# A change to a kernel

A Trainium2 kernel in Tile. Each change is traced through the code before it is run; then its result is given, and at the end why.

## The inputs

From the reference program:

~~~python
D_MODEL = 1024
BATCH = 1
SEQ = 1024
DEPTH = 1
DEC_BATCH = 8
DEC_SEQ = 8
PAST_LEN = 8192
PAGE_SIZE = 128
MIX_WIDTH = D_MODEL
W_A = MIX_WIDTH // 4
W_B = MIX_WIDTH // 4
W_C = MIX_WIDTH // 4
W_D = MIX_WIDTH - W_A - W_B - W_C
CONV_W = 4
RG_HEADS = 4
RG_HD = W_A // RG_HEADS
RG_C = 8.0
SSD_HEAD_DIM = 64
SSD_HEADS = W_B // SSD_HEAD_DIM
SSD_GROUPS = 2
SSD_STATE = 64
SSD_CHUNK = 64
SSD_BC = SSD_GROUPS * SSD_STATE
SSD_CONV_CH = W_B + 2 * SSD_BC
GDN_HEAD_DIM = 64
GDN_HEADS = W_C // GDN_HEAD_DIM
GDN_CHUNK = 64
GDN_CONV_CH = 3 * W_C
S5_GROUP = 16
S5_GROUPS = W_D // S5_GROUP
S5_STATE = 64
ALPHA = (2.0 * DEPTH) ** 0.25
BETA_OUT = (8.0 * DEPTH) ** -0.25
IN_SPLITS = (W_A, W_A,
             SSD_CONV_CH, SSD_HEADS, W_B,
             GDN_CONV_CH, GDN_HEADS, GDN_HEADS, W_C,
             W_D, W_D)
IN_COLS = sum(IN_SPLITS)
kernel_name = "hybrid_rglru_ssd_gdn_s5_step"
F32 = jnp.float32
_first_inputs = setup_inputs
_narrow_inputs = setup_inputs
~~~

The reference program's inputs, by name, type and shape:

~~~text
x_prompt: float32 [1, 1024, 1024]
x_sample: float32 [8, 8, 1024]
cache_rglru_conv: float32 [1, 8, 3, 256]
state_rglru: float32 [1, 8, 256]
cache_ssd_conv: float32 [1, 8, 3, 512]
state_ssd: float32 [1, 8, 4, 64, 64]
cache_gdn_conv: float32 [1, 8, 3, 768]
state_gdn: float32 [1, 8, 4, 64, 64]
state_s5_re: float32 [1, 8, 16, 64]
state_s5_im: float32 [1, 8, 16, 64]
w_in: float32 [1, 1024, 2828]
w_out: float32 [1, 1024, 1024]
ln_g: float32 [1, 1024]
ln_b: float32 [1, 1024]
rg_conv_w: float32 [1, 4, 256]
rg_conv_b: float32 [1, 256]
rg_gate_a_w: float32 [1, 4, 64, 64]
rg_gate_a_b: float32 [1, 256]
rg_gate_x_w: float32 [1, 4, 64, 64]
rg_gate_x_b: float32 [1, 256]
rg_lambda: float32 [1, 256]
ssd_conv_w: float32 [1, 4, 512]
ssd_conv_b: float32 [1, 512]
ssd_dt_bias: float32 [1, 4]
ssd_a_log: float32 [1, 4]
ssd_d: float32 [1, 4]
ssd_norm_w: float32 [1, 256]
gdn_conv_w: float32 [1, 4, 768]
gdn_conv_b: float32 [1, 768]
gdn_dt_bias: float32 [1, 4]
gdn_a_log: float32 [1, 4]
gdn_norm_w: float32 [1, 64]
s5_lambda_re: float32 [1, 16, 64]
s5_lambda_im: float32 [1, 16, 64]
s5_log_dt: float32 [1, 16]
s5_b_re: float32 [1, 16, 64, 16]
s5_b_im: float32 [1, 16, 64, 16]
s5_c_re: float32 [1, 16, 16, 64]
s5_c_im: float32 [1, 16, 16, 64]
s5_d: float32 [1, 256]
s5_glu_w: float32 [1, 256, 256]
s5_glu_b: float32 [1, 256]
~~~

## The kernel

This version passes the check below. Parts that the changes do not touch are left out, as marked.

~~~python
import math
from contextlib import ExitStack
import concourse.bass as bass
import concourse.tile as tile
from concourse import mybir
from concourse._compat import with_exitstack
F32 = mybir.dt.float32
F32R = mybir.dt.float32r
F16 = mybir.dt.float16
BF = mybir.dt.bfloat16
I32 = mybir.dt.int32
AF = mybir.ActivationFunctionType
OP = mybir.AluOpType
AX = mybir.AxisListType.X
PS = bass.MemoryType.PSUM
DR = bass.MemoryType.DRAM
P = 128
NP = 1024
NS = 64
T = NP + NS
CL = NP + 88
SW = CL + 3
NB = 8
ALPHA = 2.0 ** 0.25
BLOCKS = ((0, 320), (320, 704), (704, 1088))
C_AX, C_AG, C_XBC, C_DT, C_BG, C_QKV, C_BD, C_CG, C_DU, C_DG = (
# ... lines 27 to 32 left out
def hybrid_step(ctx, tc, I, O, dbg=None):
    nc = tc.nc
    mm = nc.tensor.matmul
    tr = nc.tensor.transpose
    act = nc.scalar.activation
    V = nc.vector
    G = nc.gpsimd
    tt, ts, stt = V.tensor_tensor, V.tensor_scalar, V.scalar_tensor_tensor
# ... lines 41 to 53 stand in the diff
        uid[0] += 1
        return f"{s}_{uid[0]}"
    def const(shape, dt=F32, name="c"):
        n = nm(name)
        return con.tile(shape, dt, name=n, tag=n)
    def strip(pool, dt=F32, name="s"):
        return pool.tile([P, SW], dt, name=nm(name), tag="s")
    def tmp(name="t", dt=F32):
        return bp.tile([P, 256], dt, name=nm(name), tag="t")
    def tmp2(name="u", dt=F32):
# ... lines 64 to 72 stand in the diff
    def bc(ap, n):
        return ap.unsqueeze(2).to_broadcast([ap.shape[0], ap.shape[1], n])
# ... lines 75 to 78 left out
    def load_x(i, x):
        n = NS if i == 0 else P
# ... lines 81 to 102 stand in the diff
        return his, los
# ... lines 104 to 109 left out
    xh = xp.tile([P, 8, T], F32R, name="xh", tag="xh")
    xl = xp.tile([P, 8, T], F32R, name="xl", tag="xl")
    for i in range(9):
        x, n = load_x(i, strip(cs, name="x"))
        c0 = 0 if i == 0 else NS + P * (i - 1)
        for q in range(2):
            px = bank("px")
# ... lines 117 to 170 left out
    at = [0]
# ... lines 172 to 175 left out
    for key, k in (("gdn_conv_w", 6), ("ssd_conv_w", 4)):
        add_rows(key, I[key].rearrange("j (t c) -> (j t) c", c=P), 4 * k)
    for key, k in (("gdn_conv_b", 6), ("ssd_conv_b", 4), ("rg_gate_a_b", 2), ("rg_gate_x_b", 2), ("s5_glu_b", 2)):
# ... lines 179 to 185 left out
    for key in ("rg_conv_b", "rg_lambda", "ssd_norm_w"):
# ... lines 187 to 193 left out
    def col(key, i):
        return pcol[:, rows[key] + i:rows[key] + i + 1]
    hv = const([P, 20], F32, "hv")
    for i, key in enumerate(("ssd_dt_bias", "gdn_dt_bias", "ssd_a_log", "gdn_a_log", "ssd_d")):
# ... lines 198 to 202 left out
    order = [("cache_gdn_conv", i) for i in range(6)] + [("cache_ssd_conv", i) for i in range(4)] + [
        ("cache_rglru_conv", i) for i in range(2)]
    for q in range(3):
        ct = tmp("cc")
        for j in range(4):
            key, i = order[4 * q + j]
            G.dma_start(ct[24 * j:24 * j + 24, :P], I[key].rearrange("b r (t c) -> t (b r) c", c=P)[i])
        pc = bank("pc")
        tr(pc[:, :96], ct[:96, :P], idf[:96, :96])
        V.tensor_copy(ccol[:, q], pc[:, :96])
# ... lines 213 to 228 stand in the diff
        if flip[0]:
            act(dst, src, AF.Copy)
        else:
            V.tensor_copy(dst, src)
    def gemm_strip(c0, key, i, pool):
        s = strip(pool, name="z")
        G.memset(s[:, 0:3], 0.0)
        G.tensor_copy(seqs(s[:, 1027:SW])[:, :, 0:3], cached(key, i))
        def evac(a, b, o):
            if a == 0:
                copy_out(seqs(s[:, 1027:SW])[:, :, 3:11], toks(o[:, :NS]))
# ... lines 240 to 246 stand in the diff
        act(acc[:, :CL], s[:, :CL], AF.Identity, bias=col(bkey, i), scale=col(wkey, i))
        for j in range(1, 4):
            stt(acc[:, :CL], s[:, j:j + CL], col(wkey, j * nt + i), acc[:, :CL], OP.mult, OP.add)
        return acc
    def keep_tail(s, dst):
        G.tensor_copy(dst[:, 0:3], s[:, 1024:1027])
        G.tensor_copy(dst[:, 3:27].rearrange("p (b e) -> p b e", e=3), seqs(s[:, 1027:SW])[:, :, 8:11])
    def silu_compact(s, acc):
        a0, s0 = seqs(acc[:, NP:CL])[:, :, 3:11], toks(s[:, 0:NS])
        act(s0, a0, AF.Tanh)
        act(s[:, NS:T], acc[:, :NP], AF.Tanh)
        stt(s0, s0, 1.0, a0, OP.add, OP.mult)
        stt(s[:, NS:T], s[:, NS:T], 1.0, acc[:, :NP], OP.add, OP.mult)
    def new_tails():
        return tmp("tails")[:, :162].rearrange("p (t e) -> p t e", e=27)
    def store_tails(gt, nt, oi):
        t = 0
        while t < nt:
            n = min(4, nt - t)
            pt = bank("pt")
            for j in range(n):
                tr(pt[:27, j * P:(j + 1) * P], gt[:, t + j], idf)
            o = tmp2("tl")
            copy_out(o[:27, :n * P], pt[:27, :n * P])
            nc.sync.dma_start(O[oi][0, 0, :, t * P:(t + n) * P], o[0:3, :n * P])
            nc.sync.dma_start(O[oi + 8][0].rearrange("b r c -> (b r) c")[:, t * P:(t + n) * P], o[3:27, :n * P])
            t += n
    def softplus(x, n):
        nx = small([P, n], name="nx")
# ... lines 276 to 280 left out
        ts(nx, x, 0.0, None, op0=OP.max)
# ... lines 282 to 292 left out
    def exp_fine(o, x, n):
        magic = 1.5 * 2.0 ** 23
        xc = small([P, n], name="xc")
# ... lines 296 to 322 left out
            tt(o if i == 3 else y, y, b, OP.mult)
# ... lines 324 to 330 stand in the diff
            o = ps[:, :268]
            for k in range(8):
                mm(o, xh[:, k, c0:c0 + P], whi[k], start=(k == 0), stop=False)
                mm(o, xl[:, k, c0:c0 + P], whi[k], start=False, stop=False)
                mm(o, xh[:, k, c0:c0 + P], wlo[k], start=False, stop=(k == 7))
            t = tmp("bg")
            act(t, o[:, 4:260], AF.Tanh, scale=0.5)
            stt(t, t, 1.0, o[:, 4:260], OP.add, OP.mult)
# ... lines 339 to 341 left out
    def decays(x, bias, na):
# ... lines 343 to 350 left out
        ps = bank("ac")
# ... lines 352 to 355 left out
        ac = const([P, 9, 4], F32, "ac")
        acf = ac.rearrange("p a b -> p (a b)")
        V.tensor_copy(acf, ps[:, 0:36])
        nac = const([P, 9, 4], F32, "nac")
# ... lines 360 to 366 left out
        tt(ed.rearrange("p a b -> p (a b)"), ps[:, 40:76], nacf, OP.add)
        act(ed, ed, AF.Exp)
        return dt, ac, nac, ea, el, ed
# ... lines 370 to 372 left out
    ud_d = [dr.tile([P, 8, 136], F32, name=f"dud{i}", tag=f"dud{i}") for i in range(2)]
    yd_d = [dr.tile([P, 8, 136], F32, name=f"ydd{i}", tag=f"ydd{i}") for i in range(2)]
    zd_d = [dr.tile([P, T], F32, name=f"zdd{i}", tag=f"zdd{i}") for i in range(2)]
    def s5(dp):
# ... lines 377 to 383 stand in the diff
            kw = dict(zip("abc", sh))
            for j, (u, v, op) in enumerate((((a[0], b[0]), (a[1], b[1]), OP.add if conj else OP.subtract),
                                            ((a[0], b[1]), (a[1], b[0]), OP.subtract if conj else OP.add))):
                x, y = (dt_("cm")[:, :n].rearrange(d, **kw) for _ in range(2))
# ... lines 388 to 390 left out
        pk = bank("s5p")
        for j, key in enumerate(("s5_lambda_re", "s5_lambda_im")):
# ... lines 393 to 407 left out
        for j, key in enumerate(("s5_b_re", "s5_b_im")):
# ... lines 409 to 481 left out
        sq = small([P, 2, 8], name="sq")
# ... lines 483 to 491 left out
        for j, key in enumerate(("s5_c_re", "s5_c_im")):
# ... lines 493 to 508 left out
        for j, key in enumerate(("state_s5_re", "state_s5_im")):
# ... lines 510 to 516 left out
        def sums(hf):
# ... lines 518 to 523 left out
            lg = strip(dp, name="lg")[:, :1024].rearrange("p (r q m) -> p r q m", r=2, q=4)
# ... lines 525 to 537 left out
        def lags(hf):
            tz = strip(dp, name="tz")[:, :1024].rearrange("p (g t i) -> p g t i", g=8, t=8)
            for tp in range(2):
                pt = bank("tz")
# ... lines 542 to 546 left out
        def outs(hf):
            q0 = 4 * hf
            lo = strip(dp, name="lo")[:, :1024].rearrange("p (r q t i) -> p r q t i", r=2, q=4, t=8)
# ... lines 550 to 552 left out
            for j, (u, v) in enumerate((((pa[0], ce[0]), (pa[1], ce[1])), ((pa[0], ce[2]), (pa[1], ce[0])))):
# ... lines 554 to 556 left out
                G.tensor_tensor(lo[:, j], x, y, OP.subtract)
            return lo.rearrange("p r q t i -> p r q (t i)")
        def table(hf):
            q0 = 4 * hf
            tab = strip(dp, name="tab")[:, :1024].rearrange("p (r q c) -> p r q c", r=2, q=4)
            for j in range(2):
                G.tensor_copy(tab[:, j, :, 0], u8[:, j, q0:q0 + 4])
            s = 1
            while s < P:
                cmul(tuple(tab[:, j, :, s:2 * s] for j in range(2)), tuple(tab[:, j, :, 0:s] for j in range(2)),
# ... lines 567 to 583 stand in the diff
                pv = bank("G")[:, :272].rearrange("p (r c) -> p r c", r=2)
                for r_ in range(2):
                    for g in range(2):
                        mm(pv[g * 64:(g + 1) * 64, r_], lg[:, r_, q, g * 64:(g + 1) * 64], U[:, 2 * q + g], start=True, stop=True)
                act(g_[:, :, q], pv, AF.Copy)
            gp = g_[:, :, :, 8:]
            gd = strip(dp, name="gd")[:, :1024].rearrange("p (r q c) -> p r q c", r=2, q=4)
            cmul((gd[:, 0], gd[:, 1]), tab, (gp[:, 0], gp[:, 1]), [4, P], V, G, conj=True)
            for q in range(4):
                for r_ in range(2):
                    V.tensor_tensor_scan(gd[:, r_, q], mag8[:, q0 + q:q0 + q + 1].to_broadcast([P, P]), gd[:, r_, q], 0.0, OP.mult, OP.add)
            H = strip(dp, name="H")[:, :1096].rearrange("p (r q c) -> p r q c", r=2, q=4)
            V.memset(H[:, :, :, 8:9], 0.0)
            for r_ in range(2):
                G.tensor_copy(H[:, r_, :, 0:8], hin[:, r_].rearrange("p (b q) -> p q b", q=8)[:, q0:q0 + 4])
            cmul((H[:, 0, :, 9:], H[:, 1, :, 9:]), tab, (gd[:, 0], gd[:, 1]), [4, P], V, G)
            for r_ in range(2):
                G.tensor_copy(sf[:, r_, 64 + q0:64 + q0 + 4], H[:, r_, :, 136])
            a8 = tuple(bc(pw[:, r_, 8, q0:q0 + 4], 8) for r_ in range(2))
            hs = dt_("hs")[:, :64].rearrange("p (r q b) -> p r q b", r=2, q=4)
            cmul((hs[:, 0], hs[:, 1]), a8, (H[:, 0, :, 0:8], H[:, 1, :, 0:8]), [4, 8])
            for r_ in range(2):
                tt(sf[:, r_, 0:64].rearrange("p (b q) -> p q b", q=8)[:, q0:q0 + 4], hs[:, r_], g_[:, r_, :, 0:8], OP.add)
            ys = strip(dp, name="ys")[:, :T].rearrange("p (g c) -> p g c", g=8)
            tzf = tz.rearrange("p g t i -> p g (t i)")
            ysv = ys.rearrange("p (q g) c -> p g q c", g=2)
            for q in range(0, 4, 2):
                for g2 in range(2):
                    sl = slice(g2 * 64, (g2 + 1) * 64)
                    pv = bank("y")[:, :272].rearrange("p (q c) -> p q c", q=2)
                    for j in range(2):
                        g = 2 * (q + j) + g2
                        mm(pv[:, j], tzf[:, g], U[:, g], start=True, stop=False)
                        mm(pv[:, j], lo[sl, 0, q + j], H[sl, 0, q + j, 0:136], start=False, stop=False)
                        mm(pv[:, j], lo[sl, 1, q + j], H[sl, 1, q + j, 0:136], start=False, stop=True)
                    act(ysv[:, g2, q:q + 2], pv, AF.Gelu)
            nc.sync.dma_start(yd_d[hf], ys)
            yt = strip(dp, name="yt")[:, :T].rearrange("p (t c) -> p t c", t=8)
# ... lines 622 to 640 stand in the diff
        o = tmp("sfo")
        V.tensor_copy(o[:72], pt[:72, :256])
# ... lines 643 to 647 left out
        yts = (y0, y1)
        for f in range(2):
            s = strip(dp, name="sg")
            for a, b in BLOCKS:
                pb = bank("glu")
                for k in range(2):
                    mm(pb[:, :b - a], glu[:, k, f * P:(f + 1) * P], yts[k][:, a:b], start=(k == 0), stop=(k == 1))
# ... lines 655 to 669 stand in the diff
    def h4(z):
# ... lines 671 to 677 stand in the diff
        dt, ac, nac, ea, el, ed = decays(raw[:, :, 8:12], hv[:, 4:8], nega[:, 4:8])
# ... lines 679 to 683 left out
        def norms(tiles):
            ps = bank("ssq")
            pv = ps[:, :36].rearrange("p (c h) -> p c h", h=4)
            for hp, s in enumerate(tiles):
                z = strip(cc, name="sq")
                act(z[:, :T], s[:, :T], AF.Square)
                for ti in range(9):
                    c0, n = chunk_cols(ti)
# ... lines 692 to 705 left out
        V.memset(S, 0.0)
# ... lines 707 to 713 stand in the diff
                tr(pk[:n, (2 + hp) * P:(3 + hp) * P], v[hp][:, c], idf)
            kh = r1("kh", "kh", 1)
# ... lines 716 to 743 stand in the diff
            nb = n // 64
            ah = f16("ah", "ah", 512, 2).rearrange("p (h t) -> p h t", h=4)
            al = f16("al", "ah2", 512, 2).rearrange("p (h t) -> p h t", h=4)
            V.tensor_copy(ah[:n, :, :n], A[:n, :, :n])
            G.tensor_tensor(al[:n, :, :n], A[:n, :, :n], ah[:n, :, :n], OP.subtract)
            def blocks():
                for b in range(nb):
                    yield slice(b * 64, b * 64 + 64)
# ... lines 752 to 761 stand in the diff
                t_ = pk(f16("T", "T", 256, 2))
                tt(t_[:n], pt[:n], lev[:n, l].unsqueeze(1).to_broadcast([n, 4, 64]), OP.mult)
                if l == 0:
                    mm(px[:n].rearrange("p (a t) -> p a t", t=64), idh[:n, :n], idq.to_broadcast([n, 8, 64]), start=True, stop=False, skip_group_check=True)
                pX, pY = pk(px[:, :256]), pk(px[:, 256:])
                for h in range(4):
                    for s in blocks():
                        mm(pX[s, h], idp[s] if Y is None else Y[s, h], t_[s, h], start=False, stop=False, skip_group_check=True)
# ... lines 770 to 786 stand in the diff
                    mm(pF[s, h], E[s, h], Y[s, h], start=True, stop=True)
            Yf = wk.tile([P, 4, P], F32, name=nm("Yf"), tag="py", bufs=4)
            lo, hi = slice(0, 64), slice(64, P)
            if nb == 2:
                for h in range(4):
# ... lines 792 to 801 stand in the diff
                act(x1[hi], pT_[hi], AF.Copy, scale=-1.0)
                for h in range(4):
# ... lines 804 to 809 stand in the diff
            vt, kd, Pm, Y = d["vt"], d["kd"], d["P"], d["Y"]
            first = ti == 1
            R = vt
            if not first:
                if ti == 0:
                    KS = [h4(bank("ks")[:n, :256]) for _ in range(2)]
                    ks = lambda h: KS[h % 2][:, h // 2]
                    qs = lambda h: KS[h % 2][:, 2 + h // 2]
                    S0s = strip(up, name="S0")[:, :1024].rearrange("p (z b v) -> p z b v", z=2, b=8)
# ... lines 819 to 841 left out
                R = r1("R")
                for h in range(4):
                    stt(h4(R)[:n, h], ks(h), nea[:n, ti, h:h + 1], h4(vt)[:n, h], OP.mult, OP.add)
# ... lines 845 to 855 stand in the diff
                    e = r1("elx")[:NS, :P]
# ... lines 857 to 860 left out
                    ps = bank("dS")
                    for hh in range(2):
                        h = 2 * hp + hh
                        wm = wk.tile([P, 4, P], F32, name=nm("wm"), tag="g", bufs=3).rearrange("p h t -> p (h t)").rearrange("p (b v) -> p b v", b=8)
                        tt(wm[:NS], h4(W)[:NS, h].unsqueeze(1).to_broadcast([NS, 8, 64]), bc(selq, 64), OP.mult)
                        mm(ps[hh * 64:hh * 64 + 64], kd[:NS, h * 64:(h + 1) * 64], wm[:NS].rearrange("p b v -> p (b v)"), start=True, stop=True)
                    G.tensor_tensor(S0[hp], S0[hp], bc(els, 64), OP.mult)
                    tt(S0[hp], S0[hp], ps.rearrange("p (b v) -> p b v", b=8), OP.add)
                    nc.sync.dma_start(O[15][0].rearrange("b (z hh) k v -> z (hh k) b v", hh=2)[hp], S0[hp])
            else:
                ps = bank("dS")
                for hp in range(2):
                    mm(ps[:, hp * P:(hp + 1) * P], kd[:, hp * P:(hp + 1) * P], W[:, hp * P:(hp + 1) * P], start=True, stop=True)
                for hp in range(2):
                    for hh in range(2):
# ... lines 876 to 881 stand in the diff
            o = r1("o")
            if first:
# ... lines 884 to 890 stand in the diff
            tt(m_[:n], m_[:n], rq2[:n, ti], OP.mult)
            ts(m_[:n], m_[:n], eps6, None, op0=OP.add)
# ... lines 893 to 919 stand in the diff
        drow = const([P, 4, 64], F32, "drow")
# ... lines 921 to 926 left out
        def chunk(ti):
            c0, n = chunk_cols(ti)
            c = slice(c0, c0 + n)
            px = bank("xt")
# ... lines 931 to 945 stand in the diff
                mm(pcb[g][:n, :n], BT[sl, c], CT[sl, c], start=True, stop=True)
# ... lines 947 to 952 stand in the diff
            y = r1("y")
            G.tensor_tensor(h4(y)[:n], h4(xt)[:n], drow[:n], OP.mult)
            tt(y[:n], py[:n, :256], y[:n], OP.add)
            if ti == 0:
                st = strip(up, name="st0")[:, :1024].rearrange("p (g b n) -> p g b n", g=2, b=8)
                for g in range(2):
                    nc.sync.dma_start(st[:, g], I["state_ssd"].rearrange("b (g hh) p n -> g (hh p) b n", hh=2)[g])
            if ti != 1:
# ... lines 961 to 963 left out
                else:
                    for g in range(2):
                        sl = slice(g * 64, g * 64 + 64)
                        mm(pcb[g][:, 128:256], CT[sl, c], Hs[sl].rearrange("p h d -> p (h d)"), start=True, stop=True)
# ... lines 968 to 973 stand in the diff
                pst = bank("st")
                for g in range(2):
                    sl = slice(g * 64, g * 64 + 64)
# ... lines 977 to 982 stand in the diff
            ts(s_[:n], s_[:n], 1.0 / 256, eps6, op0=OP.mult, op1=OP.add)
# ... lines 984 to 994 stand in the diff
                ph = bank("h0T")
                for bp_ in range(4):
                    tr(ph[:, bp_ * P:(bp_ + 1) * P], st[:, g, 2 * bp_:2 * bp_ + 2].rearrange("p b n -> p (b n)"), idf)
                copy_out(h0[:, g].rearrange("p z m -> p (z m)"), ph)
            selg = r1("selg").rearrange("p (g m) -> p g m", g=2)
            G.memset(selg, 0.0)
            for g in range(2):
                for b2 in range(2):
                    V.tensor_copy(selg[g * 64:(g + 1) * 64, g, b2 * 64:(b2 + 1) * 64], idf[g * 64:(g + 1) * 64, g * 64:(g + 1) * 64])
# ... lines 1004 to 1019 left out
        def sample_state(bt, xw, st):
            for g in range(2):
# ... lines 1022 to 1029 left out
                ps = bank("hs")
                mm(ps, xw[:NS, g * P:(g + 1) * P], bm[:NS].rearrange("p b n -> p (b n)"), start=True, stop=True)
                G.tensor_tensor(st[:, g], st[:, g], bc(els, 64), OP.mult)
# ... lines 1033 to 1039 stand in the diff
        V.tensor_copy(o[:, :P], pt[:, :P])
# ... lines 1041 to 1047 stand in the diff
                for hh in range(2):
                    sl = slice(hh * 64, hh * 64 + 64)
                    nc.sync.dma_start(gw[sl, j, i, sl], I[key][2 * i + hh])
# ... lines 1051 to 1056 left out
        hf = small([P, 2, 9], name="hfin")
        out = []
        for i in range(2):
            r, g = strip(up, name="r"), strip(up, name="gi")
            for j, dst in enumerate((r, g)):
                for a in range(0, CL, 384):
                    b = min(CL, a + 384)
# ... lines 1064 to 1069 stand in the diff
            act(r[:, :CL], r[:, :CL], AF.Tanh, scale=c4[:, 1, i:i + 1], bias=c4[:, 1, i:i + 1])
            q = strip(up, name="aq")
            G.tensor_tensor(q[:, :CL], a_[:, :CL], a_[:, :CL], OP.mult)
            stt(r[:, :CL], q[:, :CL], 1.0, r[:, :CL], OP.add, OP.mult)
# ... lines 1074 to 1077 left out
            V.tensor_tensor_scan(q[:, :CL], a_[:, :CL], g[:, :CL], 0.0, OP.mult, OP.add)
# ... lines 1079 to 1084 stand in the diff
        o = tmp("hfo")
        V.tensor_copy(o[:9], pt[:9, :256])
        nc.sync.dma_start(O[3][0], o[0:1])
        nc.sync.dma_start(O[11][0], o[1:9])
# ... lines 1089 to 1127 stand in the diff
        act(h_, m[:, :T], AF.Copy)
        tt(l_, m[:, :T], h_.bitcast(F32), OP.subtract)
        return h_, l_
    def gate(c0, fin_):
        g = strip(up, name="gate")
# ... lines 1133 to 1147 stand in the diff
            nc.sync.dma_start(y[:, :T], zd_d[i])
# ... lines 1149 to 1168 stand in the diff
    lnp = []
    for key in ("ln_g", "ln_b"):
        t = strip(up, name="ln")[:, :1024]
        nc.sync.dma_start(t, row(I[key]).to_broadcast([P, 1024]))
        lnp.append(t)
# ... lines 1174 to 1181 stand in the diff
            e = slice(hf * 512, hf * 512 + 512)
            c = slice(c0, c0 + P)
            for k_ in range(8):
                mm(ps, mix[k_][0][:, c], woh[:, k_, e], start=(k_ == 0), stop=False)
                mm(ps, mix[k_][0][:, c], wol[:, k_, e], start=False, stop=False)
                mm(ps, mix[k_][1][:, c], woh[:, k_, e], start=False, stop=(k_ == 7))
            stt(y[:n, e], x[:n, e], ALPHA, ps[:n], OP.mult, OP.add)
            V.bn_stats(st[:n, hf], y[:n, e])
# ... lines 1190 to 1210 left out
def kernel(**inputs):
# ... lines 1212 to 1220 left out
    for i, shape in enumerate(_OUTS):
        outs.append(nc.dram_tensor(f"out_{i}_dram", shape, F32, kind="ExternalOutput").ap())
# ... lines 1223 to 1226 left out
~~~

## The check

Each version is built for the chip and then run in the instruction-level simulator with its race detector on. The run must end, and the outputs must be finite and agree with the reference within bounds. A version can fail by a data race, a semaphore race, a deadlock, NaN or inf, wrong values, a read of memory that it has not written, or a refusal by the build. The simulator fills memory that was never written with NaN and refuses most reads of bytes that still belong to an earlier tile. Tile gives a tile its slot at its first write; tiles of one tag take their slots in the order in which the code first writes them, while other ready work may be reordered; a deadlock over slots is found when the kernel is built. The race detector takes semaphore waits and drains, with what follows from them, as order. Queue order serves between TensorE's matmuls and transposes, except in the row-tile case below; on another engine it does not order a compute instruction's write after an earlier compute instruction's read, whatever the distance. It also counts as data races, when nothing orders them, two engines on one PSUM bank and 32-partition quadrant, reads included; two matmuls from different row tiles of one tiling mode into one bank and quadrant; and two Pool instructions in which different Q7 cores both read or both write the same 16 partitions, the cores being counted from each operand's start partition. A wait on an engine's compute instruction covers its earlier compute instructions. Most reads of SBUF or PSUM bytes last written under another tensor's name are refused, padding included.

## Change 1, to the kernel above

~~~diff
--- before.py
+++ after.py
@@ -41,13 +41,13 @@
     I = {k: v[0] if k not in ("x_prompt", "x_sample") else v for k, v in I.items()}
     con = ctx.enter_context(tc.tile_pool(name="con", bufs=1))
     xp = ctx.enter_context(tc.tile_pool(name="xp", bufs=1))
-    wp = ctx.enter_context(tc.tile_pool(name="wp", bufs=2))
+    wp = ctx.enter_context(tc.tile_pool(name="wp", bufs=3))
     sm = ctx.enter_context(tc.tile_pool(name="sm", bufs=8))
     bp = ctx.enter_context(tc.tile_pool(name="bp", bufs=2))
     cs = ctx.enter_context(tc.tile_pool(name="cs", bufs=6))
     cc = ctx.enter_context(tc.tile_pool(name="cc", bufs=2))
     pg = ctx.enter_context(tc.tile_pool(name="pg", bufs=2, space=PS))
-    pm = ctx.enter_context(tc.tile_pool(name="pm", bufs=6, space=PS))
+    pm = ctx.enter_context(tc.tile_pool(name="pm", bufs=3, space=PS))
     dr = ctx.enter_context(tc.tile_pool(name="dr", bufs=1, space=DR))
     uid = [0]
     def nm(s):
@@ -64,9 +64,22 @@
         return bp.tile([P, 512], dt, name=nm(name), tag="u", bufs=1)
     def small(shape, dt=F32, name="m"):
         n = 4 * math.prod(shape[1:])
-        return sm.tile(shape, dt, name=nm(name), tag="m%d" % n, bufs={144: 6, 72: 1, 64: 4, 48: 2}.get(n, 8))
-    def bank(name="p"):
-        return pm.tile([P, 512], F32, name=nm(name), tag="m")
+        return sm.tile(shape, dt, name=nm(name), tag="m%d" % n, bufs={144: 5, 72: 1, 64: 4, 48: 2}.get(n, 8))
+    def bank(name="p", tag="b"):
+        return pm.tile([P, 512], F32, name=nm(name), tag=tag)
+    def run(g):
+        for _ in g:
+            pass
+    def merge(*streams):
+        live = [[g, 0.0, w] for g, w in streams]
+        while live:
+            e = min(live, key=lambda e: e[1] / e[2])
+            try:
+                c = next(e[0])
+                e[1] += c
+                yield c
+            except StopIteration:
+                live.remove(e)
     def dump(name, ap):
         if dbg is not None and name in dbg:
             nc.sync.dma_start(dbg[name], ap)
@@ -81,22 +94,23 @@
         nc.sync.dma_start(x[:n, :1024], xs2 if i == 0 else xp2[P * (i - 1):P * i])
         return x, n
     w_in = I["w_in"].rearrange("(k p) e -> p k e", p=P)
-    def load_w(parts):
+    def load_w(parts, kn=4, pool=None):
         n = sum(b - a for a, b in parts)
-        kn = 8 if n <= P else 4
         his, los = [], []
+        if pool is not None:
+            big = [[strip(pool, F32R, name=nm_)[:, :4 * n].rearrange("p (k n) -> p k n", k=4) for _ in range(2)] for nm_ in ("wh", "wl")]
         for k0 in range(0, 8, kn):
-            wr = wp.tile([P, 1088], F32, name=nm("wr"), tag="wr", bufs=1)
+            wr = wp.tile([P, 536], F32, name=nm("wr"), tag="wr", bufs=2)
             wv = wr[:, :kn * n].rearrange("p (k n) -> p k n", k=kn)
             o = 0
             for a, b in parts:
                 nc.sync.dma_start(wv[:, :, o:o + b - a], w_in[:, k0:k0 + kn, a:b])
                 o += b - a
-            whi = wp.tile([P, 1088], F32R, name=nm("wh"), tag="wh")
-            hv_ = whi[:, :kn * n].rearrange("p (k n) -> p k n", k=kn)
+            if pool is None:
+                hv_, lv = (wp.tile([P, 536], F32R, name=nm(t), tag=t)[:, :kn * n].rearrange("p (k n) -> p k n", k=kn) for t in ("wh", "wl"))
+            else:
+                hv_, lv = (z[k0 // 4][:, k0 % 4:k0 % 4 + kn] for z in big)
             act(hv_, wv, AF.Copy)
-            wlo = wp.tile([P, 1088], F32R, name=nm("wl"), tag="wl")
-            lv = wlo[:, :kn * n].rearrange("p (k n) -> p k n", k=kn)
             tt(lv, wv, hv_.bitcast(F32), OP.subtract)
             his += [hv_[:, k] for k in range(kn)]
             los += [lv[:, k] for k in range(kn)]
@@ -213,16 +227,20 @@
     def cached(key, i):
         n = order.index((key, i))
         return ccol[:, n // 4, 24 * (n % 4):24 * (n % 4) + 24].rearrange("p (b e) -> p b e", e=3)
+    def gemm_block(w, a, b, evac):
+        whi, wlo = w
+        ps = pg.tile([P, 512], F32, name=nm("pg"), tag="g")
+        o = ps[:, :b - a]
+        for k in range(8):
+            mm(o, whi[k], xh[:, k, a:b], start=(k == 0), stop=False)
+            mm(o, whi[k], xl[:, k, a:b], start=False, stop=False)
+            mm(o, wlo[k], xh[:, k, a:b], start=False, stop=(k == 7))
+        evac(a, b, o)
     def gemm_ch(c0, evac):
-        whi, wlo = load_w([(c0, c0 + P)])
+        w = load_w([(c0, c0 + P)])
         for a, b in BLOCKS:
-            ps = pg.tile([P, 512], F32, name=nm("pg"), tag="g")
-            o = ps[:, :b - a]
-            for k in range(8):
-                mm(o, whi[k], xh[:, k, a:b], start=(k == 0), stop=False)
-                mm(o, whi[k], xl[:, k, a:b], start=False, stop=False)
-                mm(o, wlo[k], xh[:, k, a:b], start=False, stop=(k == 7))
-            evac(a, b, o)
+            gemm_block(w, a, b, evac)
+            yield 3.7
     flip = [0]
     def copy_out(dst, src):
         flip[0] ^= 1
@@ -240,7 +258,7 @@
                 copy_out(s[:, 3:3 + b - NS], o[:, NS:])
             else:
                 copy_out(s[:, 3 + a - NS:3 + b - NS], o)
-        gemm_ch(c0 + P * i, evac)
+        yield from gemm_ch(c0 + P * i, evac)
         return s
     def conv(s, wkey, bkey, i, nt):
         acc = strip(cc, name="acc")
@@ -324,7 +342,7 @@
     raw = const([P, 9, 12], F32, "raw")
     bg_d = dr.tile([9, P, 256], F32, name="bgd", tag="bgd")
     def gemm_tok():
-        whi, wlo = load_w([(C_DT, C_DT + 260), (C_BD, C_BD + 8)])
+        whi, wlo = load_w([(C_DT, C_DT + 260), (C_BD, C_BD + 8)], 2, cs)
         for i in range(9):
             c0 = 0 if i == 0 else NS + P * (i - 1)
             ps = pg.tile([P, 512], F32, name=nm("pg"), tag="g")
@@ -377,7 +395,7 @@
         def dk(name):
             return dp.tile([P, 512], F32, name=nm(name), tag="k", bufs=4)
         def dt_(name):
-            return dp.tile([P, 512], F32, name=nm(name), tag="w", bufs=3)
+            return dp.tile([P, 512], F32, name=nm(name), tag="w", bufs=4)
         def cmul(o, a, b, sh, e0=V, e1=V, conj=False):
             n = math.prod(sh)
             d = {1: "p (a) -> p a", 2: "p (a b) -> p a b", 3: "p (a b c) -> p a b c"}[len(sh)]
@@ -567,17 +585,21 @@
                      tuple(tab[:, j, :, s - 1:s].to_broadcast([P, 4, s]) for j in range(2)), [4, s], G, G)
                 s *= 2
             return tab[:, 0], tab[:, 1]
-        def u_tile(i):
-            us = strip(dp, name="us")[:, :T].rearrange("p (s c) -> p s c", s=8)
-            def evac(a, b, o):
-                copy_out(us[:, :, a // 8:b // 8], o.rearrange("p (c s) -> p s c", s=8))
-            gemm_ch(C_DU + P * i, evac)
-            nc.sync.dma_start(ud_d[i], us)
-            U = strip(dp, name="U")[:, :T].rearrange("p (g c) -> p g c", g=8)
-            for s in range(8):
-                nc.sync.dma_start(U[s * 16:(s + 1) * 16], ud_d[i][:, s].rearrange("(g j) c -> j g c", j=16))
-            return U
-        def run(hf, U, lg, lo, tz, tab):
+        def u_tiles():
+            us = [strip(dp, name="us")[:, :T].rearrange("p (s c) -> p s c", s=8) for _ in range(2)]
+            ws = [load_w([(C_DU + P * i, C_DU + P * i + P)]) for i in range(2)]
+            for a, b in BLOCKS:
+                for i in range(2):
+                    gemm_block(ws[i], a, b, lambda a, b, o: copy_out(us[i][:, :, a // 8:b // 8], o.rearrange("p (c s) -> p s c", s=8)))
+            out = []
+            for i in range(2):
+                nc.sync.dma_start(ud_d[i], us[i])
+                U = strip(dp, name="U")[:, :T].rearrange("p (g c) -> p g c", g=8)
+                for s in range(8):
+                    nc.sync.dma_start(U[s * 16:(s + 1) * 16], ud_d[i][:, s].rearrange("(g j) c -> j g c", j=16))
+                out.append(U)
+            return out
+        def half_run(hf, U, lg, lo, tz, tab):
             q0 = 4 * hf
             g_ = strip(dp, name="G")[:, :T].rearrange("p (r q c) -> p r q c", r=2, q=4)
             for q in range(4):
@@ -622,19 +644,18 @@
             for g in range(8):
                 nc.sync.dma_start(yt[g * 16:(g + 1) * 16], yd_d[hf][:, g].rearrange("(t i) c -> i t c", i=16))
             return yt.rearrange("p t c -> p (t c)")
+        U0, U1 = u_tiles()
         lg0 = sums(0)
-        U0 = u_tile(0)
         lg1 = sums(1)
-        U1 = u_tile(1)
         gemm_tok()
         tab0 = table(0)
         tz0 = lags(0)
         lo0 = outs(0)
-        y0 = run(0, U0, lg0, lo0, tz0, tab0)
+        y0 = half_run(0, U0, lg0, lo0, tz0, tab0)
         tab1 = table(1)
         tz1 = lags(1)
         lo1 = outs(1)
-        y1 = run(1, U1, lg1, lo1, tz1, tab1)
+        y1 = half_run(1, U1, lg1, lo1, tz1, tab1)
         pt = bank("sf")
         for r_ in range(2):
             tr(pt[:72, r_ * P:(r_ + 1) * P], sf[:, r_], idf)
@@ -655,15 +676,15 @@
                 act(s[:, a:b], pb[:, :b - a], AF.Tanh, bias=col("s5_glu_b", f), scale=0.5)
             stt(s[:, :T], s[:, :T], 1.0, yts[f], OP.add, OP.mult)
             nc.sync.dma_start(zd_d[f], s[:, :T])
-    def gammas(wk, ti, ac, nac, heads):
+    def gammas(wk, ti, ac, nac, heads, ptag, stag, bufs):
         n = NS if ti == 0 else P
-        pr_ = bank("gam")
+        pr_ = bank("gam", ptag)
         pv = pr_[:n, :4 * n].rearrange("p (h t) -> p h t", h=4)
         neg = negs if ti == 0 else negp
         mm(pv, idb[:n, :n], neg.unsqueeze(1).to_broadcast([n, 4, n]), start=True, stop=False)
         for j, h in enumerate(heads):
             mm(pv[:, j], ac[:n, ti, h:h + 1].to_broadcast([n, n]), idf[:n, :n], start=False, stop=(j == 3), is_transpose=True)
-        g = wk.tile([P, 4, P], F32, name=nm("gam"), tag="g", bufs=3)
+        g = wk.tile([P, 4, P], F32, name=nm("gam"), tag=stag, bufs=bufs)
         for j, h in enumerate(heads):
             act(g[:n, j, :n], pv[:, j], AF.Exp, bias=nac[:n, ti, h:h + 1])
         return g
@@ -671,7 +692,7 @@
         return z.rearrange("p (h d) -> p h d", h=4)
     HO = (0, 2, 1, 3)
     def gdn(wk, up, q, k, v):
-        def r1(name, tag="r", bufs=6):
+        def r1(name, tag="r", bufs=4):
             return wk.tile([P, 256], F32, name=nm(name), tag=tag, bufs=bufs)
         def f16(name, tag, n, bufs):
             return wk.tile([P, n], F16, name=nm(name), tag=tag, bufs=bufs)
@@ -707,7 +728,7 @@
         def prep(ti):
             c0, n = chunk_cols(ti)
             c = slice(c0, c0 + n)
-            pk = bank("kt")
+            pk = bank("kt", "i")
             for hp in range(2):
                 tr(pk[:n, hp * P:(hp + 1) * P], k[hp][:, c], idf)
             for hp in range(2):
@@ -716,28 +737,33 @@
             tt(h4(kh[:n]), h4(pk[:n, :256]), bc(rk[:n, ti], 64), OP.mult)
             vt = r1("vt", "vk", 4)
             act(vt[:n], pk[:n, 256:], AF.Copy)
+            yield 0.4
             kd = r1("kd", "vk", 4)
             G.tensor_tensor(h4(kd[:n]), h4(kh[:n]), bc(ed[:n, ti], 64), OP.mult)
-            pT = bank("khT")
+            pT = bank("khT", "i")
             for hp in range(2):
                 tr(pT[:, hp * n:(hp + 1) * n], kh[:n, hp * P:(hp + 1) * P], idf[:n, :n])
             for hp in range(2):
                 copy_out(k[hp][:, c], pT[:, hp * n:(hp + 1) * n])
-            gam = gammas(wk, ti, ac, nac, HO)
+            yield 0.2
+            gam = gammas(wk, ti, ac, nac, HO, "i", "g", 3)
+            yield 0.6
             A = wk.tile([P, 4, P], F32, name=nm("A"), tag="g", bufs=3)
             Pm = wk.tile([P, 4, P], F32, name=nm("Pm"), tag="py", bufs=4)
-            pb = [bank("kq")[:n, :4 * n].rearrange("p (y z t) -> p y z t", y=2, z=2) for _ in range(2)]
+            pb = [bank("kq", "i")[:n, :4 * n].rearrange("p (y z t) -> p y z t", y=2, z=2) for _ in range(2)]
             for y, rhs in enumerate((k, q)):
                 for hp in range(2):
                     for hh in range(2):
                         sl = slice(hh * 64, hh * 64 + 64)
                         mm(pb[hh][:, y, hp], k[hp][sl, c], rhs[hp][sl, c], start=True, stop=True)
+            yield 1.7
             for hh in range(2):
                 for hp in range(2):
                     h = 2 * hp + hh
                     stt(A[:n, 2 * hh + hp, :n], pb[hh][:, 0, hp], beta[:n, ti, h:h + 1], gam[:n, 2 * hh + hp, :n], OP.mult, OP.mult)
                 tt(Pm[:n, 2 * hh:2 * hh + 2, :n], pb[hh][:, 1], gam[:n, 2 * hh:2 * hh + 2, :n], OP.mult)
             G.affine_select(A[:n, :, :n], A[:n, :, :n], pattern=[[0, 4], [1, n]], compare_op=OP.not_equal, fill=1.0, base=0, channel_multiplier=-1)
+            yield 0.1
             return dict(ti=ti, n=n, c=c, vt=vt, kd=kd, A=A, P=Pm)
         def invert(d):
             n, A = d["n"], d["A"]
@@ -752,10 +778,10 @@
             def pk(z):
                 return z.rearrange("p (h t) -> p h t", h=4)
             idq = idp[:n].unsqueeze(1)
-            px = bank("XY")
+            px = bank("XY", "i")
             X = Y = None
             for l in range(3 if n == NS else 6):
-                pt = pk(bank("T")[:, :256])
+                pt = pk(bank("T", "i")[:, :256])
                 for h in range(4):
                     for s in blocks():
                         mm(pt[s, h], ah[s, h, s], idp[s] if X is None else X[s, h], start=True, stop=True)
@@ -770,17 +796,19 @@
                 for h in range(4):
                     for s in blocks():
                         mm(pY[s, h], t_[s, h], idp[s] if Y is None else Y[s, h], start=False, stop=h == 3, skip_group_check=True)
-                XY = f16("XY", "XY", 512, 4)
+                XY = f16("XY", "XY", 512, 3)
                 act(XY[:n], px[:n], AF.Copy)
                 X, Y = pk(XY[:, :256]), pk(XY[:, 256:])
-            pe = pk(bank("E")[:, :256])
+                yield 0.7
+            pe = pk(bank("E", "i")[:, :256])
             for h in range(4):
                 for s in blocks():
                     mm(pe[s, h], ah[s, h, s], X[s, h], start=True, stop=False)
                     mm(pe[s, h], al[s, h, s], X[s, h], start=False, stop=True)
             E = pk(f16("E", "T", 256, 2))
             tt(E[:n], pe[:n], idq.to_broadcast([n, 4, 64]), OP.subtract)
-            pf = bank("F")
+            yield 0.5
+            pf = bank("F", "i")
             pF, pX1 = pk(pf[:, :256]), pk(pf[:, 256:])
             for h in range(4):
                 for s in blocks():
@@ -792,10 +820,11 @@
                     mm(pX1[lo, h], Y[lo, h], E[lo, h], start=True, stop=True)
             for s in blocks():
                 tt(Yf[s, :, s], Y[s], pF[s], OP.subtract)
+            yield 0.3
             if nb == 2:
                 x1 = pk(r1("x1", "kh2", 1))
                 tt(x1[lo], X[lo], pX1[lo], OP.subtract)
-                pj = bank("J")
+                pj = bank("J", "i")
                 pT_, pY_ = pk(pj[:, :256]), pk(pj[:, 256:])
                 for h in range(4):
                     mm(pT_[hi, h], A[lo, h, hi], x1[lo, h], start=True, stop=True)
@@ -804,6 +833,7 @@
                     mm(pY_[lo, h], x1[hi, h], Yf[hi, h, hi], start=True, stop=True)
                 act(Yf[lo, :, hi], pY_[lo], AF.Copy)
                 G.memset(Yf[hi, :, lo], 0.0)
+                yield 0.9
             d["Y"] = Yf
         def state(d):
             ti, n, c = d["ti"], d["n"], d["c"]
@@ -845,11 +875,13 @@
                 qd = r1("qd")
                 for h in range(4):
                     act(h4(qd)[:n, h], qs(h), AF.Copy, scale=ea[:n, ti, h:h + 1])
+                yield 1.0
             pw_ = bank("w")
             for h in range(4):
                 mm(pw_[:n, h * 64:(h + 1) * 64], Y[:n, HO.index(h), :n], h4(R)[:n, h], start=True, stop=True)
             W = r1("W")
             tt(h4(W)[:n], h4(pw_[:n, :256]), bc(beta[:n, ti], 64), OP.mult)
+            yield 0.8
             if ti == 0:
                 for hp in range(2):
                     pe = bank("els")
@@ -876,6 +908,7 @@
                         sl = slice(hh * 64, hh * 64 + 64)
                         h = 2 * hp + hh
                         stt(S[sl, hp, sl], S[sl, hp, sl], el[sl, ti, h:h + 1], ps[sl, hp * P + hh * 64:hp * P + hh * 64 + 64], OP.mult, OP.add)
+            yield 0.5
             po = bank("o")
             for h in range(4):
                 mm(po[:n, h * 64:(h + 1) * 64], Pm[:n, HO.index(h), :n], h4(W)[:n, h], start=True, stop=True)
@@ -884,7 +917,8 @@
                 V.tensor_copy(o[:n], po[:n, :256])
             else:
                 tt(o[:n], po[:n, :256], qd[:n], OP.add)
-            sq = r1("osq")
+            yield 0.8
+            sq = qd if not first else r1("osq")
             act(sq[:n], o[:n], AF.Square)
             m_ = small([P, 4], name="oss")
             V.tensor_reduce(m_[:n], h4(sq)[:n], AX, OP.add)
@@ -893,27 +927,37 @@
             rs = small([P, 4], name="ors")
             G.tensor_tensor(rs[:n], m_[:n], mexp[:n, :4], OP.pow)
             tt(rs[:n], rs[:n], rq8[:n, ti], OP.mult)
-            on = r1("on")
+            on = o
+            yield 0.1
             tt(h4(on)[:n], h4(o)[:n], bc(rs[:n], 64), OP.mult)
             pt = bank("oT")
             for hp in range(2):
                 tr(pt[:, hp * n:(hp + 1) * n], on[:n, hp * P:(hp + 1) * P], idf[:n, :n])
             for hp in range(2):
                 copy_out(v[hp][:, c], pt[:, hp * n:(hp + 1) * n])
-        for ti in (1, 2, 3, 4, 5, 6, 7, 8, 0):
-            d = prep(ti)
-            invert(d)
-            state(d)
+            yield 0.2
+        yield 1.0
+        ds = {}
+        def make(ti):
+            ds[ti] = yield from prep(ti)
+            yield from invert(ds[ti])
+        seq = (1, 2, 3, 4, 5, 6, 7, 8, 0)
+        yield from make(1)
+        for ti, nx in zip(seq, seq[1:] + (None,)):
+            if nx is None:
+                yield from state(ds[ti])
+            else:
+                yield from merge((state(ds[ti]), 3.5), (make(nx), 9.0))
         po = tmp("Sout")[:, :P].rearrange("p (z v) -> p z v", z=2)
         for hh in range(2):
             sl = slice(hh * 64, hh * 64 + 64)
             V.tensor_copy(po[sl], S[sl, :, sl])
         nc.sync.dma_start(O[7][0, 0].rearrange("(z hh) k v -> (hh k) z v", hh=2), po)
     def ssd(wk, up, x, BT, CT):
-        def r1(name, tag="r", bufs=6):
-            return wk.tile([P, 256], F32, name=nm(name), tag=tag, bufs=bufs)
+        def r1(name):
+            return wk.tile([P, 256], F32, name=nm(name), tag="b1", bufs=5)
         def g2(name):
-            return wk.tile([P, 4, P], F32, name=nm(name), tag="g", bufs=3)
+            return wk.tile([P, 4, P], F32, name=nm(name), tag="b2", bufs=2)
         dt, ac, nac, ea, el, ed = decays(raw[:, :, 0:4], hv[:, 0:4], nega[:, 0:4])
         wd = const([P, 9, 4], F32, "wd")
         tt(wd, ed, dt, OP.mult)
@@ -931,15 +975,17 @@
             for j in range(2):
                 tr(px[:n, j * P:(j + 1) * P], x[j][:, c], idf)
             tr(px[:n, 256:384], BT[:, c], idf)
-            xt = r1("xt", "vk", 4)
+            xt = r1("xt")
             act(xt[:n], px[:n, :256], AF.Copy)
             bt = r1("bt")
             act(bt[:n, :P], px[:n, 256:384], AF.Copy)
-            xw = r1("xw", "vk", 4)
+            xw = r1("xw")
             tt(h4(xw)[:n], h4(px[:n, :256]), bc(wd[:n, ti], 64), OP.mult)
-            bg = r1("bg", "kh", 1)
+            bg = r1("bg")
             nc.sync.dma_start(bg[:n], bg_d[ti, :n])
-            gam = gammas(wk, ti, ac, nac, (0, 1, 2, 3))
+            yield 0.3
+            gam = gammas(wk, ti, ac, nac, (0, 1, 2, 3), "b", "b2", 2)
+            yield 0.6
             pcb = [bank("cb0"), bank("cb1")]
             for g in range(2):
                 sl = slice(g * 64, g * 64 + 64)
@@ -947,6 +993,7 @@
             M = g2("M")
             for h in range(4):
                 stt(M[:n, h, :n], gam[:n, h, :n], dt[:n, ti, h:h + 1], pcb[h // 2][:n, :n], OP.mult, OP.mult)
+            yield 0.5
             py = bank("yd")
             for h in range(4):
                 mm(py[:n, h * 64:(h + 1) * 64], M[:n, h, :n], h4(xt)[:n, h], start=True, stop=True)
@@ -968,6 +1015,7 @@
                     yof = lambda h: pcb[h // 2][:, 128 + 64 * (h % 2):192 + 64 * (h % 2)]
                 for h in range(4):
                     stt(h4(y)[:n, h], yof(h), ea[:n, ti, h:h + 1], h4(y)[:n, h], OP.mult, OP.add)
+            yield 1.2
             if ti == 0:
                 sample_state(bt, xw, st)
             else:
@@ -977,6 +1025,7 @@
                     mm(pst[sl, :P], bt[:, g * 64:g * 64 + 64], xw[:, g * P:(g + 1) * P], start=True, stop=True)
                 for hh in range(2):
                     stt(Hs[:, hh], Hs[:, hh], elh[:, ti, hh:hh + 1], pst[:, hh * 64:hh * 64 + 64], OP.mult, OP.add)
+            yield 0.5
             stt(y[:n], y[:n], 0.5, bg[:n], OP.mult, OP.mult)
             s_ = small([P, 1], name="yss")
             act(bg[:n], y[:n], AF.Square, accum_out=s_[:n])
@@ -984,11 +1033,13 @@
             rs = small([P, 1], name="yrs")
             G.tensor_tensor(rs[:n], s_[:n], mexp[:n, :1], OP.pow)
             ts(y[:n], y[:n], rs[:n], None, op0=OP.mult)
+            yield 0.1
             pt = bank("yT")
             for j in range(2):
                 tr(pt[:, j * n:(j + 1) * n], y[:n, j * P:(j + 1) * P], idf[:n, :n])
             for j in range(2):
                 act(x[j][:, c], pt[:, j * n:(j + 1) * n], AF.Copy, scale=col("ssd_norm_w", j))
+            yield 0.2
         def sample_off(c, st):
             h0 = strip(up, name="h0T")[:, :1024].rearrange("p (g z m) -> p g z m", g=2, z=4)
             for g in range(2):
@@ -1033,7 +1084,7 @@
                 tt(st[:, g], st[:, g], ps.rearrange("p (b n) -> p b n", b=8), OP.add)
                 nc.sync.dma_start(O[13][0].rearrange("b (g hh) p n -> g (hh p) b n", hh=2)[g], st[:, g])
         for ti in (1, 2, 3, 4, 5, 6, 7, 8, 0):
-            chunk(ti)
+            yield from chunk(ti)
         pt = bank("hT")
         tr(pt[:, :P], Hs.rearrange("p h d -> p (h d)"), idf)
         o = tmp("ho")
@@ -1041,7 +1092,7 @@
         for g in range(2):
             nc.sync.dma_start(O[5][0, 0].rearrange("(g hh) p n -> g (hh p) n", hh=2)[g], o[:, g * 64:(g + 1) * 64])
     def rglru(wk, up, xc):
-        gw = wk.tile([P, 4, P], F32, name=nm("gw"), tag="g", bufs=3).rearrange("p (j i) m -> p j i m", j=2)
+        gw = wk.tile([P, 4, P], F32, name=nm("gw"), tag="b2", bufs=2).rearrange("p (j i) m -> p j i m", j=2)
         G.memset(gw, 0.0)
         for j, key in enumerate(("rg_gate_a_w", "rg_gate_x_w")):
             for i in range(2):
@@ -1064,6 +1115,7 @@
                     pb = bank("rg")
                     mm(pb[:, :b - a], gw[:, j, i], xc[i][:, a:b], start=True, stop=True)
                     act(dst[:, a:b], pb[:, :b - a], AF.Tanh, bias=col(("rg_gate_a_b", "rg_gate_x_b")[j], i), scale=0.5)
+                yield 2.0
             stt(g[:, :CL], g[:, :CL], 1.0, xc[i][:, :CL], OP.add, OP.mult)
             a_ = xc[i]
             act(a_[:, :CL], r[:, :CL], AF.Exp, scale=c4[:, 0, i:i + 1], bias=c4[:, 0, i:i + 1])
@@ -1079,6 +1131,7 @@
             G.tensor_copy(hf[:, i, 0:1], q[:, NP - 1:NP])
             G.tensor_copy(hf[:, i, 1:9], seqs(q[:, NP:CL])[:, :, 10])
             out.append(q)
+            yield 0.1
         pt = bank("hf")
         for i in range(2):
             tr(pt[:9, i * P:(i + 1) * P], hf[:, i], idf)
@@ -1089,39 +1142,38 @@
         return out
     with tc.tile_pool(name="dp", bufs=11, reuse_waits="tile") as dp:
         s5(dp)
+    def conv_in(c0, key, wkey, bkey, i, nt, pool, tails, silu=True):
+        s = yield from gemm_strip(c0, key, i, pool)
+        acc = conv(s, wkey, bkey, i, nt)
+        keep_tail(s, tails[:, i])
+        if silu:
+            silu_compact(s, acc)
+        return s if silu else acc
     tails = new_tails()
     z = {}
-    for i in (2, 3, 0, 1, 4, 5):
-        s = gemm_strip(C_QKV, "cache_gdn_conv", i, cs)
-        acc = conv(s, "gdn_conv_w", "gdn_conv_b", i, 6)
-        keep_tail(s, tails[:, i])
-        silu_compact(s, acc)
-        z[i] = s
-    store_tails(tails, 6, 6)
+    def in_c():
+        for i in (2, 3, 0, 1, 4, 5):
+            z[i] = yield from conv_in(C_QKV, "cache_gdn_conv", "gdn_conv_w", "gdn_conv_b", i, 6, cs, tails)
+        store_tails(tails, 6, 6)
+    run(in_c())
     q, k, v = (z[0], z[1]), (z[2], z[3]), (z[4], z[5])
     up = ctx.enter_context(tc.tile_pool(name="up", bufs=6, reuse_waits="tile"))
-    with tc.tile_pool(name="wk", bufs=1, reuse_waits="tile") as wk:
-        gdn(wk, up, q, k, v)
-        z = []
+    wk_ = tc.tile_pool(name="wk", bufs=1, reuse_waits="tile")
+    wk = wk_.__enter__()
+    zb, xc, hA = [], [], []
+    def side():
         tails = new_tails()
         for i in range(4):
-            s = gemm_strip(C_XBC, "cache_ssd_conv", i, up)
-            acc = conv(s, "ssd_conv_w", "ssd_conv_b", i, 4)
-            keep_tail(s, tails[:, i])
-            silu_compact(s, acc)
-            z.append(s)
+            zb.append((yield from conv_in(C_XBC, "cache_ssd_conv", "ssd_conv_w", "ssd_conv_b", i, 4, up, tails)))
         store_tails(tails, 4, 4)
-        ssd(wk, up, z[0:2], z[2], z[3])
-        mixB = z[0:2]
-        xc = []
         tails = new_tails()
         for i in range(2):
-            s = gemm_strip(C_AX, "cache_rglru_conv", i, up)
-            xc.append(conv(s, "rg_conv_w", "rg_conv_b", i, 2))
-            keep_tail(s, tails[:, i])
+            xc.append((yield from conv_in(C_AX, "cache_rglru_conv", "rg_conv_w", "rg_conv_b", i, 2, up, tails, silu=False)))
         store_tails(tails, 2, 2)
-        hA = rglru(wk, up, xc)
-    fin = ctx.enter_context(tc.tile_pool(name="fin", bufs=7, reuse_waits="tile"))
+    def mixers():
+        yield from ssd(wk, up, zb[0:2], zb[2], zb[3])
+        hA.extend((yield from rglru(wk, up, xc)))
+    run(merge((gdn(wk, up, q, k, v), 100.0), (side(), 66.0)))
     def split(m, pools_):
         h_ = strip(pools_[0], F32R, name="mh")[:, :T]
         l_ = strip(pools_[1], F32R, name="ml")[:, :T]
@@ -1133,15 +1185,10 @@
         def evac(a, b, o):
             act(g[:, a:b], o, AF.Tanh, scale=0.5)
             stt(g[:, a:b], g[:, a:b], 1.0, o, OP.add, OP.mult)
-        gemm_ch(c0, evac)
+        yield from gemm_ch(c0, evac)
         fin_(g)
         return g
     mix = [None] * 8
-    for i in range(2):
-        mix[2 + i] = split(mixB[i], (cs, cs))
-    for i in range(2):
-        g = gate(C_CG + P * i, lambda g: stt(g[:, :T], v[i][:, :T], col("gdn_norm_w", 0), g[:, :T], OP.mult, OP.mult))
-        mix[4 + i] = split(g, (fin, fin))
     def fin_d(i):
         def f(g):
             y = strip(up, name="yD")
@@ -1149,20 +1196,33 @@
             gv = g[:, :T].rearrange("p (c t) -> p c t", t=8)
             stt(gv, gv, 0.25, y[:, :T].rearrange("p (t c) -> p c t", t=8), OP.mult, OP.mult)
         return f
-    for i in range(2):
-        mix[6 + i] = split(gate(C_DG + P * i, fin_d(i)), ((cs, fin), (cs, fin))[i])
     def fin_a(i):
         def f(g):
             stt(toks(g[:, :NS]), toks(g[:, :NS]), 0.5, seqs(hA[i][:, NP:CL])[:, :, 3:11], OP.mult, OP.mult)
             stt(g[:, NS:T], g[:, NS:T], 0.5, hA[i][:, :NP], OP.mult, OP.mult)
         return f
+    def gates_cd():
+        for i in range(2):
+            g = yield from gate(C_CG + P * i, lambda g: stt(g[:, :T], v[i][:, :T], col("gdn_norm_w", 0), g[:, :T], OP.mult, OP.mult))
+            mix[4 + i] = split(g, (cs, cs))
+        for i in range(2):
+            g = yield from gate(C_DG + P * i, fin_d(i))
+            mix[6 + i] = split(g, ((cs, cs), (cc, cc))[i])
+    run(merge((mixers(), 40.0), (gates_cd(), 44.0)))
+    wk_.__exit__(None, None, None)
+    fin = ctx.enter_context(tc.tile_pool(name="fin", bufs=8, reuse_waits="tile"))
     for i in range(2):
-        mix[i] = split(gate(C_AG + P * i, fin_a(i)), ((fin, cc), (cc, up))[i])
+        mix[2 + i] = split(zb[i], (fin, fin))
+    def gates_a():
+        for i in range(2):
+            g = yield from gate(C_AG + P * i, fin_a(i))
+            mix[i] = split(g, (fin, fin))
+    run(gates_a())
     woh = xp.tile([P, 8, 1024], F32R, name="woh", tag="xh")
     wol = xp.tile([P, 8, 1024], F32R, name="wol", tag="xl")
     w_out = I["w_out"].rearrange("(k p) e -> p k e", p=P)
     for k_ in range(8):
-        wr = wp.tile([P, 1088], F32, name=nm("wo"), tag=("wr", "wh", "wl", "wh", "wl")[k_ % 5], bufs=1 if k_ % 5 == 0 else 2)[:, :1024]
+        wr = strip(up, name="wo")[:, :1024]
         nc.sync.dma_start(wr, w_out[:, k_])
         act(woh[:, k_], wr, AF.Copy)
         tt(wol[:, k_], wr, woh[:, k_].bitcast(F32), OP.subtract)
@@ -1174,8 +1234,8 @@
     for i in range(9):
         n = NS if i == 0 else P
         c0 = 0 if i == 0 else NS + P * (i - 1)
-        x, _ = load_x(i, wp.tile([P, 1088], F32, name=nm("x"), tag="wl"))
-        y = wp.tile([P, 1088], F32, name=nm("y"), tag="wh")
+        x, _ = load_x(i, strip(up, name="x"))
+        y = strip(up, name="y")
         st = small([P, 2, 6], name="bn")
         for hf in range(2):
             ps = pg.tile([P, 512], F32, name=nm("pg"), tag="g")
~~~

### Trace

1. Hunks in order, what each alters.
 - Pools: `wp` bufs 2→3, `pm` bufs 6→3. `bank` takes a tag "b" or "i". `small` tag m144 goes 6→5. `run` and `merge` are new.
 - `load_w`: wr/wh/wl tiles shrink 1088→536, `kn` defaults to 4, optional pool of strips.
 - `gemm_block` is split out of `gemm_ch`, which becomes a generator; `gemm_strip` delegates to it.
 - `gemm_tok`: `kn`=2, weights in `cs` strips. `dt_` bufs 3→4.
 - `u_tiles` replaces `u_tile`: both weight sets loaded, blocks interleaved. `run` in s5 becomes `half_run`.
 - `gammas`: tags passed in. gdn: r bufs 6→4, XY 4→3, banks tagged "i", yields, `sq = qd`, `on = o`, `merge` of state and next make.
 - ssd: tags b1 (5) and b2 (2). rglru: gw on b2.
 - Driver: `side`, `mixers`, `gates_cd`, `gates_a`; `fin` bufs 8; output weights, x and y move to `up` strips.

2. PSUM budget. Does 2+3 overrun eight banks? `pg` holds 2 tiles of 512 fp32, one 2 KiB bank each. `pm` holds 3 for "b" and 3 for "i". The total is 8, and the Trainium skill's PSUM page gives 8 banks per partition. It fits exactly.

3. SBUF. `wp` was 5×4352 = 21760 bytes and becomes (2+3+3)×2144 = 17152, a saving of 4608. `dt_` adds 2048 in `dp`. In `wk`, b1 adds 5×1024 and b2 2×2048, while r and XY give back 2048 and 1024: net +6144. `fin` gains one strip of 4460 after `wk` closes. Net growth is under 2 KiB in the worst phase, and the total cannot be formed from what is printed.

4. `load_w` shapes. With n=128, kn=4: 512 ≤ 536. With n=268, kn=2: 536 ≤ 536. A `cs` strip needs 4×268=1072 ≤ SW=1115. For k0=2, `z[0][:, 2:4]`; for k0=4, `z[1][:, 0:2]`. `gemm_tok` holds 4 of the 6 `cs` strips. Indices are correct.

5. Late binding in `u_tiles`: `lambda a, b, o: copy_out(us[i]...)`. Could `i` be wrong? `gemm_block` calls `evac` before the loop advances, so `us[i]` is the intended tile.

6. Slots in `u_tiles`. `ws = [load_w(...) for i in range(2)]` runs two loads, each with k0 = 0 and 4. Each trip makes one tile of tag "wh" and one of tag "wl", without a bufs argument, so the pool's 3 applies. Naming them in order: wh0, wh1 (set 0), wh2, wh3 (set 1); likewise wl0..wl3. That is four live tiles on three slots. Question: can wh3 get a slot?
 - wh3's first write `act(hv_, wv, AF.Copy)` needs wh0, wh1 or wh2 released.
 - wh0 and wh1 are read by every `gemm_block(ws[0], ...)`, the last being block (704, 1088).
 - wh2 is read by every `gemm_block(ws[1], ...)`.
 - So wh3 cannot be written before set 0's matmuls for the third block are done.

7. Can reordering let set 0's third block run first? Each `gemm_block` takes `pg.tile(..., tag="g")`, with two slots. The order of first writes within the tag is fixed: p0 (set 0, block 0), p1 (set 1, block 0), p2 (set 0, block 1), p3 (set 1, block 1), p4 (set 0, block 2), p5 (set 1, block 2).
 - p0: set 0's weights are loaded; it completes, its evac reads it, its slot frees.
 - p1: k=0..3 use wh2/wl2, which fit in the third slots. Its k=4..7 matmuls need wh3. It holds a slot unfinished.
 - p2: takes p0's slot, completes, is evacuated and frees it.
 - p3: must be written before p4. Its k=0 matmul needs only wh2, so it takes the free slot, and then needs wh3 from k=4 on.
 - p4: both "g" slots are held by p1 and p3. Neither can reach its evac without wh3.
 - wh3 waits for p4's matmuls, the last readers of wh0 and wh1.
 The ring is: wh3 → release of wh0/wh1 → p4 → release of p1 or p3 → wh3. Strict program order on TensorE meets it even sooner, at p1's k=4 matmul, which precedes set 0's block 1. No permitted order escapes.

8. Could an escape lie in `wr`? Its tiles number four on 2 slots, each released after `act` and `tt` read it; the fourth `wr` is loaded but its readers wait on wh3. This neither causes nor cures the ring. Earlier left-out users of "wh" could only hold slots, not add one. The removed form loaded one set, ran its three blocks, then loaded the next, so only one tile per tag was live in a `gemm_ch`.

9. Remaining places, briefly.
 - `gemm_ch` via `merge`: at a concurrent moment only one gemm stream (`side`, or `gates_cd`) is active, needing 2 of 3 wh slots. It closes.
 - gdn "i": px is held across the loop in `invert`, with pt rotating; two or three banks suffice. prep's two `kq` banks come after gam's reads. It closes.
 - `state`'s ti=0 branch: KS takes 2 of 3 "b" banks; the omitted lines there are not judged.
 - `sq = qd`: qd's last read is in the `o` add, before the Square overwrites it, ordered by Tile's dependency tracking.
 - gdn's `on = o` is an in-place elementwise product, same layout.
 - ssd b1: xt, bt, xw, bg, y make exactly 5 per chunk; the `selg` and omitted `r1` uses at ti=0 are partly unseen, so not decided.

10. Weighing. The slot ring in `u_tiles` arises on the first use in s5, on every schedule, and the scheduler that assigns slots must meet it at build time, before any simulated instruction. Shapes and space seen give no earlier refusal. The forecast is a deadlock over the "wh"/"wl" slots and the two "g" banks.

Verdict before the run: it deadlocks (chance of passing: 4 in 100).

### Result

The version deadlocked.

~~~text
DeadlockException: Deadlock detected!
Tile wh_149_609 (needed by I-611, InstActivation from kernel.py::113) is waiting for a slot of tag 'wh' of pool 'wp' (bufs=3); all of that tag's slots are held by wh_140_591, wh_143_597, wh_146_603.
Tile pg_155_717 (needed by I-718, InstMatmult from kernel.py::235) is waiting for a slot of tag 'g' of pool 'pg' (bufs=2); all of that tag's slots are held by pg_152_639, pg_154_691.
Tile z_361_1855 (needed by I-1856, InstMemset from kernel.py::253) is waiting for a slot of tag 's' of pool 'cs' (bufs=6); all of that tag's slots are held by wh_175_873, wh_176_874, wl_177_875, wl_178_876, z_339_1645, z_350_1750.
Tile wr_343_1654 (needed by I-1655, InstDMACopy from kernel.py::107) is waiting for a slot of tag 'wr' of pool 'wp' (bufs=2); all of that tag's slots are held by wr_148_607, wr_340_1648.
Tile cm_168_832 (needed by I-834, InstTensorTensor from kernel.py::406) is waiting for a slot of tag 'w' of pool 'dp' (bufs=4); all of that tag's slots are held by cm_160_790, cm_161_791, cm_162_795, cm_163_796.
If the tiles on a line above must be live at the same time, raise bufs= for their tag or give some of them another tag.
  line 1283, in kernel: with tile.TileContext(nc) as tc:
~~~

## Trying a fix

Steps 6 and 7 name the ring: `wh_149_609` waits on `wh_140_591`, `wh_143_597`, `wh_146_603`; `pg_155_717` waits on `pg_152_639`, `pg_154_691`. The second set moves to `cs`. The last `C_DG` gate, likely ringing over `up` with `q` in `rglru`, moves behind the mixers.

~~~diff
--- before.py
+++ after.py
@@ -588,5 +588,5 @@
         def u_tiles():
             us = [strip(dp, name="us")[:, :T].rearrange("p (s c) -> p s c", s=8) for _ in range(2)]
-            ws = [load_w([(C_DU + P * i, C_DU + P * i + P)]) for i in range(2)]
+            ws = [load_w([(C_DU + P * i, C_DU + P * i + P)], 4, (None, cs)[i]) for i in range(2)]
             for a, b in BLOCKS:
                 for i in range(2):
@@ -1206,7 +1206,6 @@
             g = yield from gate(C_CG + P * i, lambda g: stt(g[:, :T], v[i][:, :T], col("gdn_norm_w", 0), g[:, :T], OP.mult, OP.mult))
             mix[4 + i] = split(g, (cs, cs))
-        for i in range(2):
-            g = yield from gate(C_DG + P * i, fin_d(i))
-            mix[6 + i] = split(g, ((cs, cs), (cc, cc))[i])
+        g = yield from gate(C_DG, fin_d(0))
+        mix[6] = split(g, (cs, cs))
     run(merge((mixers(), 40.0), (gates_cd(), 44.0)))
     wk_.__exit__(None, None, None)
@@ -1215,4 +1214,6 @@
         mix[2 + i] = split(zb[i], (fin, fin))
     def gates_a():
+        g = yield from gate(C_DG + P, fin_d(1))
+        mix[7] = split(g, (cc, cc))
         for i in range(2):
             g = yield from gate(C_AG + P * i, fin_a(i))
~~~

Set 0 needs two of three `wh` slots, set 1 four of six `cs` strips; no pool grows. The moved gate keeps `rglru` at six `up` strips: `zb` two, `q` two, `r`, `gi`. Otherwise its `g` would be a seventh, waiting for `yD`, which comes after `q`. Left-out uses of `b1`, `up` and the SBUF total remain the risk, so passing is about as likely as not. Chance of passing: 57 in 100.

The patched version passed the check.

The run confirms that the build now orders the program and that the check passes; the patched version was not run on a chip. Moving set 1 to `cs` cures the ring and keeps the interleaved blocks. The moved `C_DG` gate is more order than was shown to be needed: it rested on left-out lines, no message names `up`, and no run tested it alone. It gives up that gate's overlap with the mixers.

## Why change 1 failed

The deciding rule is the stated one of Tile: tiles of one tag are first written in code order, and each takes its slot at its first write. An early tile may wait for a slot whose last reader lies behind it in the code only if that reader can run without the tile. Here that reader needs a `g` bank, and both are held by matmuls that wait for the tile. Before the change, `gemm_ch` ran all three blocks of one set before it loaded the next, so the matmuls that free a weight slot never waited for a later set's weight tile. The message's `z`, `wr` and `cm` lines are likely downstream, since the patch leaves those slot counts alone.

On a chip. The build stops while the instructions are being ordered, so no program exists and nothing reaches a chip.

The trace in hindsight. Steps 6 and 7 decided it and hold; the message's slot list bears out step 7's order of banks. Recounted: `wp` 21760 to 17152 bytes, `wk` plus 6144, eight PSUM banks, 1072 within 1115. Step 9 left the `ti=0` banks and the `selg` use of b1 open. The patched version keeps those tags and counts and passes, so those doubts close, as does whether the space total that step 3 could not form fits. Step 8's view that `wr` neither causes nor cures the ring agrees with the message, which lists `wr_148_607` as held. The fear of a second ring over `up` stays unsettled by the run, which moved the gate together with the weights.

To carry over. When a change loads two weight sets before interleaving their matmuls, count all live tiles of each tag over both sets against its slots, then check whether the readers that would free a slot need accumulation banks held by matmuls awaiting the missing tile.
